# Causal masking of the mLSTM decay weights moved from clamped gaps on the Vector engine to a select after the exponential on the Pool engine, with the constants set up accordingly

A Trainium2 kernel in raw Bass, reviewed for correctness before it was run.

## The reference

~~~python
import jax, jax.numpy as jnp
from jax import lax
import numpy as np
D_MODEL = 2048
BATCH = 1
SEQ = 256
DEPTH = 1
N_MIXERS = 2
EPS = 1e-6
ML_HEADS = 8
ML_DQK = 128
ML_DV = 256
ML_CHUNK = 64
GATE_CAP = 15.0
SW_HEADS = 32
SW_KV_HEADS = 4
SW_HEAD_DIM = 64
SW_WINDOW = 128
SW_BLOCK = 128
D_FF = 5632
CONV_WIDTH = 3
kernel_name = "hybrid_mlstm_swa_convffn_adaln"
def rms_norm(x, eps=EPS):
    xf = x.astype(jnp.float32)
    return (xf * lax.rsqrt(jnp.mean(xf * xf, axis=-1, keepdims=True) + eps)).astype(x.dtype)
def modulation(c, w_mod, b_mod):
    m = jax.nn.silu(c) @ w_mod + b_mod
    return jnp.split(m[:, None, :], 6, axis=-1)
def mlstm_mixer(h, w_in, gate_bias, h_norm, w_out):
    B, S, _ = h.shape
    H, dk, dv, L = ML_HEADS, ML_DQK, ML_DV, ML_CHUNK
    f32 = jnp.float32
    proj = h @ w_in
    q, k, v, o, g = jnp.split(proj, [H * dk, 2 * H * dk, 2 * H * dk + H * dv, 2 * H * dk + 2 * H * dv], axis=-1)
    g = g.astype(f32) + gate_bias.astype(f32)
    g = GATE_CAP * jnp.tanh(g / GATE_CAP)
    i_pre = g[..., :H]
    log_f = jax.nn.log_sigmoid(g[..., H:])
    q = q.reshape(B, S, H, dk).astype(f32)
    k = k.reshape(B, S, H, dk).astype(f32) * (dk ** -0.5)
    v = v.reshape(B, S, H, dv).astype(f32)
    NC = S // L
    def chunks(t):
        t = t.reshape(B, NC, L, H, *t.shape[3:])
        return jnp.moveaxis(t, (1, 3), (0, 2))
    causal = jnp.tril(jnp.ones((L, L), dtype=bool))
    def step(carry, xs):
        C, n, m = carry
        qc, kc, vc, ic, fc = xs
        b = jnp.cumsum(fc, axis=-1)
        dmat = jnp.where(causal, b[..., :, None] - b[..., None, :] + ic[..., None, :], -jnp.inf)
        m_inter = b + m[..., None]
        m_t = jnp.maximum(m_inter, jnp.max(dmat, axis=-1))
        w_inter = jnp.exp(m_inter - m_t)
        p = jnp.exp(dmat - m_t[..., None]) * jnp.einsum('bhtd,bhsd->bhts', qc, kc)
        num = w_inter[..., None] * jnp.einsum('bhtd,bhdv->bhtv', qc, C) + jnp.einsum('bhts,bhsv->bhtv', p, vc)
        den = w_inter * jnp.einsum('bhtd,bhd->bht', qc, n) + jnp.sum(p, axis=-1)
        h_c = num / jnp.maximum(jnp.abs(den), jnp.exp(-m_t))[..., None]
        total = b[..., -1]
        g_s = total[..., None] - b + ic
        m_new = jnp.maximum(total + m, jnp.max(g_s, axis=-1))
        w_s = jnp.exp(g_s - m_new[..., None])
        decay = jnp.exp(total + m - m_new)
        C_new = decay[..., None, None] * C + jnp.einsum('bhs,bhsd,bhsv->bhdv', w_s, kc, vc)
        n_new = decay[..., None] * n + jnp.einsum('bhs,bhsd->bhd', w_s, kc)
        return (C_new, n_new, m_new), h_c
    init = (jnp.zeros((B, H, dk, dv), f32), jnp.zeros((B, H, dk), f32), jnp.zeros((B, H), f32))
    _, hs = lax.scan(step, init, (chunks(q), chunks(k), chunks(v), chunks(i_pre), chunks(log_f)))
    hs = jnp.moveaxis(hs, (0, 2), (1, 3)).reshape(B, S, H, dv)
    hs = rms_norm(hs) * h_norm.astype(f32).reshape(H, dv)
    out = jax.nn.sigmoid(o.astype(f32)) * hs.reshape(B, S, H * dv)
    return out.astype(h.dtype) @ w_out
def swa_mixer(h, w_qkv, q_norm, k_norm, sinks, w_out):
    B, S, _ = h.shape
    Hq, Hk, hd, BLK = SW_HEADS, SW_KV_HEADS, SW_HEAD_DIM, SW_BLOCK
    G = Hq // Hk
    f32 = jnp.float32
    qkv = h @ w_qkv
    q, k, v = jnp.split(qkv, [Hq * hd, Hq * hd + Hk * hd], axis=-1)
    q = rms_norm(q.reshape(B, S, Hk, G, hd)) * q_norm
    k = rms_norm(k.reshape(B, S, Hk, hd)) * k_norm
    v = v.reshape(B, S, Hk, hd)
    NB = S // BLK
    q_blocks = q.reshape(B, NB, BLK, Hk, G, hd).swapaxes(0, 1)
    def band(t):
        tp = jnp.pad(t, ((0, 0), (BLK, 0), (0, 0), (0, 0)))
        tb = tp.reshape(B, NB + 1, BLK, Hk, hd)
        return jnp.concatenate([tb[:, :-1], tb[:, 1:]], axis=2).swapaxes(0, 1)
    r = jnp.arange(2 * BLK)
    i = jnp.arange(BLK)
    rel = BLK + i[:, None] - r[None, :]
    band_mask = (rel >= 0) & (rel < SW_WINDOW)
    scale = hd ** -0.5
    sink_logits = sinks.astype(f32).reshape(Hk, G)[None, :, :, None, None]
    def block_attn(args):
        j, qb, kb, vb = args
        valid = band_mask & (r[None, :] + j * BLK >= BLK)
        s = jnp.einsum('bikgd,brkd->bkgir', qb.astype(f32), kb.astype(f32)) * scale
        s = jnp.where(valid, s, -jnp.inf)
        sink = jnp.broadcast_to(sink_logits, s.shape[:-1] + (1,))
        p = jax.nn.softmax(jnp.concatenate([s, sink], axis=-1), axis=-1)[..., :-1]
        return jnp.einsum('bkgir,brkd->bikgd', p, vb.astype(f32)).astype(qb.dtype)
    out = lax.map(block_attn, (jnp.arange(NB), q_blocks, band(k), band(v)))
    out = out.swapaxes(0, 1).reshape(B, S, Hq * hd)
    return out @ w_out
def conv_ffn(h, w_up, conv_w, conv_b, w_down):
    S = h.shape[1]
    u = h @ w_up
    up = jnp.pad(u, ((0, 0), (CONV_WIDTH - 1, 0), (0, 0)))
    u = sum(up[:, j:j + S] * conv_w[j] for j in range(CONV_WIDTH)) + conv_b
    gate, val = jnp.split(u, 2, axis=-1)
    return (jax.nn.silu(gate) * val) @ w_down
def setup_inputs(seed: int = 0) -> dict:
    key = jax.random.key(seed)
    ks = jax.random.split(key, 24)
    D, F = D_MODEL, D_FF
    H = ML_HEADS
    ml_in = 2 * H * ML_DQK + 2 * H * ML_DV + 2 * H
    sw_in = (SW_HEADS + 2 * SW_KV_HEADS) * SW_HEAD_DIM
    def nrm(k, shape, scale):
        return jax.random.normal(k, shape, jnp.float32) * scale
    f_bias = jnp.linspace(3.0, 6.0, H, dtype=jnp.float32)
    gate_bias = jnp.concatenate([nrm(ks[4], (H,), 0.1), f_bias + nrm(ks[5], (H,), 0.1)])
    return {
        "x": nrm(ks[0], (BATCH, SEQ, D), 1.0),
        "c": nrm(ks[1], (BATCH, D), 1.0),
        "l0_w_mod": nrm(ks[2], (D, 6 * D), 0.5 * D ** -0.5),
        "l0_b_mod": nrm(ks[3], (6 * D,), 0.01),
        "l0_w_in": nrm(ks[6], (D, ml_in), D ** -0.5),
        "l0_gate_bias": gate_bias,
        "l0_h_norm": 1.0 + nrm(ks[7], (H * ML_DV,), 0.02),
        "l0_w_out": nrm(ks[8], (H * ML_DV, D), (H * ML_DV) ** -0.5),
        "l0_w_up": nrm(ks[9], (D, 2 * F), D ** -0.5),
        "l0_conv_w": nrm(ks[10], (CONV_WIDTH, 2 * F), CONV_WIDTH ** -0.5),
        "l0_conv_b": nrm(ks[11], (2 * F,), 0.01),
        "l0_w_down": nrm(ks[12], (F, D), F ** -0.5),
        "l1_w_mod": nrm(ks[13], (D, 6 * D), 0.5 * D ** -0.5),
        "l1_b_mod": nrm(ks[14], (6 * D,), 0.01),
        "l1_w_qkv": nrm(ks[15], (D, sw_in), D ** -0.5),
        "l1_q_norm": 1.0 + nrm(ks[16], (SW_HEAD_DIM,), 0.02),
        "l1_k_norm": 1.0 + nrm(ks[17], (SW_HEAD_DIM,), 0.02),
        "l1_sinks": nrm(ks[18], (SW_HEADS,), 1.0),
        "l1_w_out": nrm(ks[19], (SW_HEADS * SW_HEAD_DIM, D), (SW_HEADS * SW_HEAD_DIM) ** -0.5),
        "l1_w_up": nrm(ks[20], (D, 2 * F), D ** -0.5),
        "l1_conv_w": nrm(ks[21], (CONV_WIDTH, 2 * F), CONV_WIDTH ** -0.5),
        "l1_conv_b": nrm(ks[22], (2 * F,), 0.01),
        "l1_w_down": nrm(ks[23], (F, D), F ** -0.5),
    }
def reference(x, c, l0_w_mod, l0_b_mod, l0_w_in, l0_gate_bias, l0_h_norm, l0_w_out, l0_w_up, l0_conv_w, l0_conv_b, l0_w_down, l1_w_mod, l1_b_mod, l1_w_qkv, l1_q_norm, l1_k_norm, l1_sinks, l1_w_out, l1_w_up, l1_conv_w, l1_conv_b, l1_w_down):
    mod_params = [(l0_w_mod, l0_b_mod), (l1_w_mod, l1_b_mod)]
    ffn_params = [(l0_w_up, l0_conv_w, l0_conv_b, l0_w_down), (l1_w_up, l1_conv_w, l1_conv_b, l1_w_down)]
    for layer in range(DEPTH):
        sh1, sc1, g1, sh2, sc2, g2 = modulation(c, *mod_params[layer])
        hm = rms_norm(x) * (1.0 + sc1) + sh1
        if layer % N_MIXERS == 0:
            y = mlstm_mixer(hm, l0_w_in, l0_gate_bias, l0_h_norm, l0_w_out)
        else:
            y = swa_mixer(hm, l1_w_qkv, l1_q_norm, l1_k_norm, l1_sinks, l1_w_out)
        x = x + g1 * y
        hf = rms_norm(x) * (1.0 + sc2) + sh2
        x = x + g2 * conv_ffn(hf, *ffn_params[layer])
    return x
_drawn_inputs = setup_inputs
def setup_inputs(seed=0):
    import zlib
    import numpy as np
    out = dict(_drawn_inputs(seed))
    spreads = {}
    factors = {'l0_b_mod': 4.938, 'l0_h_norm': 78.974, 'l0_conv_b': 87.613}
    for name, (base, spread) in spreads.items():
        noise = np.random.default_rng([zlib.crc32(name.encode()), seed]).standard_normal(out[name].shape)
        drawn = base * np.exp(spread * noise) if base else spread * noise
        out[name] = __import__('jax').numpy.asarray(drawn.astype(out[name].dtype))
    for name, factor in factors.items():
        out[name] = (out[name] * factor).astype(out[name].dtype)
    return out
~~~

## The kernel before

This version passed the check below.

Parts that the change does not touch are left out, as marked.

~~~python
import concourse.bass as bass
from concourse import mybir
from contextlib import ExitStack
def hybrid_mlstm_convffn_adaln_kernel(nc, x_d, c_d, w_mod, b_mod, w_in, gate_bias, h_norm, w_out,
                                      w_up, conv_w, conv_b, w_down, out_d):
    f32 = mybir.dt.float32
    f32r = mybir.dt.float32r
    ALU = mybir.AluOpType
    ACT = mybir.ActivationFunctionType
    ds = bass.ds
    P = 128
    SEQ, D = x_d.shape[1], x_d.shape[2]
    TB = SEQ // P
    KT = D // P
    H = gate_bias.shape[0] // 2
    DV = h_norm.shape[0] // H
    DK = (w_in.shape[1] - 2 * H * DV - 2 * H) // (2 * H)
    F = w_down.shape[0]
    FT = F // P
    COL_K, COL_V, COL_O, COL_G = H * DK, 2 * H * DK, 2 * H * DK + H * DV, 2 * H * DK + 2 * H * DV
    EPS, GATE_CAP = 1e-6, 15.0
    QUARTER = 512
    UNIT = D
    HALF = UNIT // 2
    MASKED = 1e4
    assert (TB, KT, DK, DV, H) == (2, 16, 128, 256, 8) and FT == 44
    K_FIRST = 6
    PAIRS = (K_FIRST // 2, (KT - K_FIRST) // 2)
    PASS = ([("V", j) for j in range(4)] + [("O", j) for j in range(4)]
            + [("K", 0), ("K", 1), ("Q", 0), ("Q", 1)],
            [("K", 0), ("K", 1), ("Q", 0), ("Q", 1)]
            + [(kind, j) for j in range(4) for kind in "VO"])
    STRIPS = len(PASS[0])
    V_PASS1 = STRIPS * PAIRS[0]
    V_VO = V_PASS1 + 4 * PAIRS[1]
    V_OUT = V_PASS1 + STRIPS * PAIRS[1]
    STRIP_COL = {"K": COL_K, "Q": 0, "V": COL_V, "O": COL_O}
    U_OUT = V_OUT // 2
    CHUNKS = [16, 16, 12]
    U_UP, U_DOWN, u = [], [], U_OUT + 16
    for n in CHUNKS:
        U_UP.append(u)
        U_DOWN.append(u + 2 * n)
        u += 3 * n
    N_UNITS = u
    F_TILE = [0, 16, 32]
    OUT_ORDER = [(0, 0), (0, 1), (0, 2), (1, 0), (1, 1), (1, 2), (0, 3), (1, 3)] \
# ... lines 48 to 50 left out
    MOD_ORDER = [C_SC1, C_SH1, C_G1, C_SC2, C_SH2, C_G2]
    M0_COLS, M1_COLS = K_FIRST * P, (KT - K_FIRST) * P
    MODS_ALONE = 2 * KT
    MOD_SLOT = [V_PASS1 + p for p in (5, 7, 8, 10, 12, 13, 15, 17, 18)] \
# ... lines 55 to 58 left out
    MOD_WIDE = 2 * KT
    WIDE_LOADS = KT // 4
    MOD_LOAD = [V_PASS1 + 5, V_PASS1 + 6] + [max(V_PASS1 + 6, p + 11) for p in MOD_SLOT[:MOD_WIDE]] \
        + [V_OUT + 11, V_OUT + 11] + [max(V_OUT + 11, p + 11) for p in MOD_SLOT[MOD_WIDE:-4]]
    E_SCORES, E_PV, E_HT, E_HEAD = 6, 10, 14, 5
    E_GATE = 19
    ROW_KB = (96, 97, 98, 99, 100, 102, 111, 112)
    KQ_TURN = [PAIRS[1] * (s + 1) + 1 for s in range(4)]
    KQ_COPY = [r + 2 for r in KQ_TURN]
    with ExitStack() as ctx:
        def sem(name):
            return ctx.enter_context(nc.semaphore(name))
        KB = 1024
        BASE = (nc.sbuf_base + 63) // 64 * 64
# ... lines 73 to 81 left out
        g_bc = place("g_bc", [P, D], 96 * KB)
        m_bc = [place(f"m_bc{h}", [P, SEQ], ROW_KB[h] * KB) for h in range(H)]
        x = place("x", [P, TB, D], 104 * KB)
        hm = place("hm", [P, KT, 2, SEQ], 120 * KB, f32r)
# ... lines 86 to 96 left out
        V_END = 168 * KB + 4 * H * TB * (DV + 1)
# ... lines 98 to 101 left out
        rstd_diag = place("rstd_diag", [P, TB, P], 193 * KB)
        tail = V_END + 16 * KB
        c_rows = place("c_rows", [KT, P], 96 * KB)
        hn_rows = place("hn_rows", [KT, P], 96 * KB + 512)
        cv_rows = place("cv_rows", [2 * FT, 4, P], 97 * KB)
        weights = place("weights", [P, 384], 104 * KB)
        probs = place("probs", [P, 384], 104 * KB + 1536)
        gated = place("gated", [P, TB, DV], 107 * KB)
        o_sig = place("o_sig", [P, TB, DV], 109 * KB)
        h_junk = place("h_junk", [P, TB, DV], 113 * KB)
        a_em = place("a_em", [P, 4, H], 115 * KB)
        f_row = place("f_row", [H, SEQ], 113 * KB)
        th_i = place("th_i", [H, SEQ], 114 * KB)
        neg_lf = place("neg_lf", [H, SEQ], 115 * KB)
        neg_b = place("neg_b", [H, SEQ], 116 * KB)
        a_row = place("a_row", [H, SEQ], 117 * KB)
        neg_m = place("neg_m", [H, SEQ], 118 * KB)
        em_row = place("em_row", [H, SEQ], 119 * KB)
        y_acc = place("y_acc", [P, TB, D], 184 * KB)
        conv_gate = place("conv_gate", [P, 2, SEQ], 80 * KB)
        conv_val = place("conv_val", [P, 2, SEQ], 82 * KB)
        act_full = place("act_full", [P, 2, SEQ], 84 * KB)
        up_sum = place("up_sum", [P, 2, SEQ], 86 * KB)
        ident = place("ident", [P, P], tail)
        ones = place("ones", [P, P], tail + 512)
        mask = place("mask", [P, SEQ], tail + KB)
        wg_hi = place("wg_hi", [P, 2 * H * KT], tail + 2 * KB, f32r)
        wg_lo = place("wg_lo", [P, 2 * H * KT], tail + 3 * KB, f32r)
        wg_raw = place("wg_raw", [P, KT, 2 * H], tail + 5 * KB)
        F_ROW0 = 8 * H
        m_row = place("m_row", [H, SEQ], tail + 5 * KB)
        ones_row = place("ones_row", [H, SEQ], tail + 4 * KB)
        y_tmp = place("y_tmp", [P, TB, QUARTER], tail + 2 * KB)
        cT = place("cT", [P, KT], tail + 6144)
        hnT = place("hnT", [P, KT], tail + 6208)
        cvT = place("cvT", [P, 4 * 2 * FT], tail + 6272)
        scale_p = place("scale_p", [P, KT], tail + 7680)
        shift_p = place("shift_p", [P, KT], tail + 7744)
        small = place("small", [P, 14, TB], tail + 7808)
        (ss, ms, rstd, den_sq, h_ss, h_ms, minus_half) = (small[:, n, :] for n in range(7))
        gate_b, gate_b15 = small[0:H, 11, :], small[0:H, 12, :]
        h_scale = small[:, 13, :]
        ps = ctx.enter_context(nc.psum_tensor("ps", [P, 8, 512], f32))
        m_rows_d = nc.dram_tensor("m_rows", [H, SEQ], f32, kind="Internal").ap()
        c_in, hn_in, cv_in, gb_in = sem("c_in"), sem("hn_in"), sem("cv_in"), sem("gb_in")
        sp_began = sem("sp_began")
        x_in = [sem(f"x_in{t}") for t in range(TB)]
        wg_in = sem("wg_in")
        consts_made = sem("consts_made")
        pool_step = sem("pool_step")
        m0_in = [sem(f"m0_in{s}") for s in range(8)]
        m0_used, m0_summed = sem("m0_used"), sem("m0_summed")
# ... lines 154 to 177 left out
        xT_copied = sem("xT_copied")
        ss_summed, eps_set = sem("ss_summed"), sem("eps_set")
        y_last, z_made, diag_made, rstd_row, t_made = (sem("y_last"), sem("z_made"), sem("diag_made"),
                                                       sem("rstd_row"), sem("t_made"))
        hm_hi_made, hm_scaled, hm_made = sem("hm_hi_made"), sem("hm_scaled"), sem("hm_made")
        wg_hi_made, wg_made = sem("wg_hi_made"), sem("wg_made")
        kqT_ready, kqT_copied = sem("kqT_ready"), sem("kqT_copied")
        g_ready, f_copied = sem("g_ready"), sem("f_copied")
        gb_scaled = sem("gb_scaled")
        th_made, ef_made, lf_made = sem("th_made"), sem("ef_made"), sem("lf_made")
        b_made, a_made, m_made, nm_made, em_made = (sem("b_made"), sem("a_made"), sem("m_made"),
                                                    sem("nm_made"), sem("em_made"))
        aem_ready, aem_made = sem("aem_ready"), sem("aem_made")
        g_summed = sem("g_summed")
        g_copied = sem("g_copied")
        low_taken, up_made, conv_done = sem("low_taken"), sem("up_made"), sem("conv_done")
        y_taken, y_seeded = sem("y_taken"), sem("y_seeded")
        m_out, v_ones = sem("m_out"), sem("v_ones")
        m_bc_in = [sem(f"m_bc_in{h}") for h in range(H)]
        scores_made = sem("scores_made")
        gaps_made = sem("gaps_made")
        exp_made, probs_made, pv_done = sem("exp_made"), sem("probs_made"), sem("pv_done")
        den_sq_made, h_ss_made, h_ms_made = sem("den_sq_made"), sem("h_ss_made"), sem("h_ms_made")
        h_scale_made = sem("h_scale_made")
        hT_ready, tanh_made, sig_made = sem("hT_ready"), sem("tanh_made"), sem("sig_made")
        gated_made, o_hi_made, o_made = sem("gated_made"), sem("o_hi_made"), sem("o_made")
        y_scaled = sem("y_scaled")
        x_added = sem("x_added")
        conv_base, tap1_made = sem("conv_base"), sem("tap1_made")
        silu_made, act_hi_made, prod_made = sem("silu_made"), sem("act_hi_made"), sem("prod_made")
        pair_done = sem("pair_done")
        out_stored = sem("out_stored")
        RAW0 = 8
        SUM_BANK = (3, 0)
        def m0_adds(i):
            return (1,) if i % 2 == 0 else (0, 1)
        def m0_added(i):
            return sum(len(m0_adds(j)) for j in range(i + 1)), sum(2 - len(m0_adds(j)) for j in range(i + 1))
        def mod_place(k):
            if MOD_WIDE <= k < 3 * KT:
                j = k - MOD_WIDE
# ... lines 219 to 235 left out
        def bank_heads(n, m, b):
            heads = 2 if PASS[n][m - n * STRIPS][0] in "VO" else 4
            return ps[:, strip_banks(m) + b, :].rearrange("p (h d) -> p h d", h=heads)
        def head_at(e, offset):
            h, rest = divmod(e - offset, E_HEAD)
            return h if rest == 0 and 0 <= h < H else None
        def wait_from_1(engine, semaphore, count):
            if count > 0:
# ... lines 244 to 252 left out
        def _(sp):
# ... lines 254 to 359 left out
                    load_up(1, i, r, 4 * i)
            load_down_chunk(1, 0)
            with sp.Fori(0, CHUNKS[2] // 2) as i:
                for r in range(4):
                    load_up(2, i, r, 4 * i)
            load_down_chunk(2, 0)
            for q in range(4):
                for t in range(TB):
                    sp.wait_ge(x_added, 2 + 2 * (4 + q) + t + 1)
                    sp.dma_start(out_d[0, t * P:(t + 1) * P, q * QUARTER:(q + 1) * QUARTER],
                                 x[:, t, q * QUARTER:(q + 1) * QUARTER]).then_inc(out_stored, 16)
            sp.wait_ge(out_stored, 16 * 4 * TB)
        @block.gpsimd
        def _(pool):
            pool.sem_inc(raw_done, RAW0)
            pool.sem_inc(mod_done, 2)
            pool.sem_inc(y_scaled, 4)
            pool.sem_inc(x_added, 2)
            pool.sem_inc(pair_done, 2)
            nc.gpsimd.memset(ident[:], 0.0).then_inc(pool_step, 1)
            nc.gpsimd.memset(mask[:], 0.0).then_inc(pool_step, 1)
            pool.wait_ge(pool_step, 2)
            nc.gpsimd.affine_select(out=ident[:], in_=ident[:], compare_op=ALU.not_equal, fill=1.0,
                                    base=0, pattern=[[-1, P]], channel_multiplier=1)\
                     .then_inc(consts_made, 1)
            nc.gpsimd.affine_select(out=mask[:, 0:P], in_=mask[:, 0:P], compare_op=ALU.is_ge,
                                    fill=MASKED, base=0, pattern=[[1, P]], channel_multiplier=-1)\
                     .then_inc(consts_made, 1)
            nc.gpsimd.memset(ones[:], 1.0).then_inc(consts_made, 1)
            nc.gpsimd.memset(minus_half, -0.5).then_inc(consts_made, 1)
            def clear_acc(n):
                nc.gpsimd.memset(acc[:, n % 2, :], 0.0).then_inc(acc_cleared, 1)
                pool.wait_ge(acc_cleared, n + 1)
                col = MOD_ORDER[n]
                pool.dma_start(acc[0:1, n % 2, :], b_mod[col:col + D].rearrange("(a n) -> a n", a=1))\
                    .then_inc(acc_ready[n % 2], 16)
            pool.wait_ge(sq_made, TB)
            nc.gpsimd.tensor_scalar(ms, ss, 1.0 / D, EPS, ALU.mult, ALU.add).then_inc(ms_made, 1)
            pool.wait_ge(ms_made, 1)
            nc.gpsimd.tensor_tensor(rstd, ms, minus_half, ALU.pow).then_inc(rstd_made, 1)
            pool.wait_ge(colsum_done, 4)
            clear_acc(2)
            pool.wait_ge(colsum_done, 6)
            clear_acc(3)
            pool.dma_start(wg_raw[:], w_in[:, COL_G:COL_G + 2 * H].rearrange("(k p) n -> p k n", p=P))\
                .then_inc(wg_in, 16)
            pool.wait_ge(wg_in, 16)
            for j in range(4):
                src = wg_raw[:, j // 2 * 8:j // 2 * 8 + 8, j % 2 * H:(j % 2 + 1) * H]
                hi = wg_hi[:, j * 8 * H:(j + 1) * 8 * H].rearrange("p (k h) -> p k h", h=H)
                lo = wg_lo[:, j * 8 * H:(j + 1) * 8 * H].rearrange("p (k h) -> p k h", h=H)
                nc.gpsimd.tensor_copy(hi, src).then_inc(wg_hi_made, 1)
                pool.wait_ge(wg_hi_made, j + 1)
                nc.gpsimd.tensor_tensor(lo, src, hi.bitcast(f32), ALU.subtract).then_inc(wg_made, 1)
            def head(h):
                pool.wait_ge(h_ms_made, 2 * h + 2)
                wait_from_1(pool, gated_made, 2 * h)
                nc.gpsimd.tensor_tensor(h_scale, h_ms, minus_half, ALU.pow).then_inc(h_scale_made, 1)
                pool.wait_ge(tanh_made, h + 1)
                nc.gpsimd.tensor_scalar(o_sig[:], o_sig[:], 0.5, 0.5, ALU.mult, ALU.add)\
                         .then_inc(sig_made, 1)
            nc.gpsimd.memset(v[:, :, :, DV], 1.0).then_inc(v_ones, 1)
            pool.wait_ge(g_ready, 1)
            nc.gpsimd.memset(ones_row[:], 1.0).then_inc(consts_made, 1)
            pool.wait_ge(m_made, 1)
            pool.dma_start(m_rows_d[:, :], m_row[:]).then_inc(m_out, 16)
            pool.wait_ge(m_out, 16)
            for h in range(H):
                pool.dma_start(m_bc[h][:], m_rows_d[h, :].partition_broadcast(P)).then_inc(m_bc_in[h], 16)
            for h in range(5):
                head(h)
            pool.wait_ge(g_summed, 4)
            clear_acc(4)
            for h in range(5, H):
                head(h)
            def add_y(i):
                for t in range(TB):
                    pool.wait_ge(y_scaled, 4 + 2 * i + t + 1)
                    part = x[:, t, ds(i * QUARTER, QUARTER)]
                    nc.gpsimd.tensor_tensor(part, part, y_tmp[:, t, :], ALU.add).then_inc(x_added, 1)
            for t in range(TB):
                pool.wait_ge(x_in[t], 32)
            nc.gpsimd.memset(ss_quarter[:, :, 4], EPS).then_inc(eps_set, 1)
            with pool.Fori(0, 3) as i:
                add_y(i)
            pool.wait_ge(colsum_done, 10)
            clear_acc(5)
            pool.wait_ge(ss_summed, 1)
            nc.gpsimd.tensor_tensor(rstd, ms, minus_half, ALU.pow).then_inc(rstd_made, 1)
            for n, tiles in enumerate(CHUNKS):
                with pool.Fori(0, tiles // 2) as i:
                    for k in range(2):
# ... lines 452 to 454 left out
                        pool.wait_ge(conv_done, 4 * i + 2 * pair + 2)
                        nc.gpsimd.tensor_tensor(act_full[:, k, :], conv_gate[:, k, :],
                                                conv_val[:, k, :], ALU.mult).then_inc(prod_made, 1)
                        pool.wait_ge(prod_made, 2 * i + pair + 1)
                        pool.wait_ge(act_hi_made, 2 * i + pair + 1)
                        nc.gpsimd.tensor_tensor(act_lo[:, part], act_full[:, k, :],
                                                act_hi[:, part].bitcast(f32), ALU.subtract)\
                                 .then_inc(pair_done, 1)
        @block.scalar
        def _(act):
# ... lines 465 to 486 left out
            def normalise(n):
                act.wait_ge(rstd_made, n + 1)
                for t in range(TB):
                    nc.scalar.activation(xn0[:, t, :], x[:, t, :], ACT.Copy,
                                         scale=rstd[:, t:t + 1]).then_inc(xn_made, 1)
            def copy_xT0():
                for g in range(KT // 2):
# ... lines 494 to 497 left out
            def modulate_hi(n, first, last):
                for k in range(first, last):
                    nc.scalar.activation(hm_hi[:, k, :], xnT[:, k, :], ACT.Identity,
                                         bias=shift_p[:, k:k + 1], scale=scale_p[:, k:k + 1])\
                             .then_inc(hm_hi_made, 1)
            nc.scalar.preload_act_table(ACT.Silu)
# ... lines 504 to 528 left out
            def scale_shift(n, count, src, out, plus_one):
                act.wait_ge(colsum_done, count)
                if plus_one:
                    nc.scalar.activation(out, src, ACT.Copy, bias=1.0).then_inc(sc_made, 1)
                else:
                    nc.scalar.activation(out, src, ACT.Copy).then_inc(sc_made, 1)
# ... lines 535 to 602 left out
            def attend(e):
                if e == 0:
                    act.wait_ge(g_ready, 1)
                    nc.scalar.activation(f_row[:], ps[F_ROW0:F_ROW0 + H, 2, 0:SEQ], ACT.Copy)\
                             .then_inc(f_copied, 1)
                    act.wait_ge(gb_scaled, 1)
                    nc.scalar.activation(th_i[:], ps[0:H, 2, 0:SEQ], ACT.Tanh, bias=gate_b15[:, 0:1],
                                         scale=1.0 / GATE_CAP).then_inc(th_made, 1)
                    act.wait_ge(f_copied, 1)
                    nc.scalar.activation(f_row[:], f_row[:], ACT.Tanh, bias=gate_b15[:, 1:2],
                                         scale=1.0 / GATE_CAP).then_inc(th_made, 1)
                    nc.scalar.preload_act_table_set("natural_log_exp_and_others")
                if e == 1:
                    act.wait_ge(th_made, 2)
                    nc.scalar.activation(f_row[:], f_row[:], ACT.Exp, scale=-GATE_CAP)\
                             .then_inc(ef_made, 1)
                    act.wait_ge(ef_made, 1)
                    act.wait_ge(consts_made, 5)
                    nc.scalar.activation(neg_lf[:], f_row[:], ACT.Ln, bias=ones_row[:, 0:1])\
                             .then_inc(lf_made, 1)
                if e == 2:
                    act.wait_ge(nm_made, 1)
                    nc.scalar.activation(em_row[:], neg_m[:], ACT.Exp).then_inc(em_made, 1)
                if e == 4:
                    nc.scalar.preload_act_table_set("exp_and_others")
                    act.wait_ge(aem_ready, 1)
                    nc.scalar.activation(a_em[:, 0:2, :].rearrange("p a h -> p (a h)"), ps[:, 0, 0:2 * H],
                                         ACT.Copy).then_inc(aem_made, 1)
                    nc.scalar.activation(a_em[:, 2:4, :].rearrange("p a h -> p (a h)"),
                                         ps[:, 0, 2 * H:4 * H], ACT.Square, scale=EPS ** 0.5)\
                             .then_inc(aem_made, 1)
                h = head_at(e, E_PV + 2)
                if h is not None:
                    act.wait_ge(evac1, 2 * (4 + 2 * (h // 2) + 2))
                    wait_from_1(act, gated_made, 2 * h)
                    nc.scalar.activation(o_sig[:], o_acc[:, h, :, :], ACT.Tanh, scale=0.5)\
                             .then_inc(tanh_made, 1)
                h = head_at(e, E_SCORES + 1)
                if h is not None:
                    if h == 0:
                        act.wait_ge(aem_made, 2)
                    wait_from_1(act, probs_made, h)
                    act.wait_ge(m_bc_in[h], 16)
                    nc.scalar.activation(weights[:, P:SEQ], m_bc[h][:, P:SEQ], ACT.Exp,
                                         bias=a_em[:, 0, h:h + 1], scale=-1.0).then_inc(exp_made, 1)
                    act.wait_ge(gaps_made, 2 * h + 2)
                    own = weights[:].rearrange("p (b t) -> p b t", b=3)[:, 0:3:2, :]
                    nc.scalar.activation(own, own, ACT.Exp, scale=-1.0).then_inc(exp_made, 1)
                h = head_at(e, E_PV + 1)
                if h is not None:
                    act.wait_ge(pv_done, h + 1)
                    wait_from_1(act, h_ms_made, 2 * h)
                    nc.scalar.activation(den_sq, ps[:, 2:4, DV], ACT.Square, scale=EPS ** 0.5)\
                             .then_inc(den_sq_made, 1)
                    for t in range(TB):
                        nc.scalar.activation(h_junk[:, t, :], ps[:, 2 + t, 0:DV], ACT.Square,
                                             scale=float(DV) ** -0.5, accum_out=h_ss[:, t:t + 1])\
                                 .then_inc(h_ss_made, 1)
                h = head_at(e, E_HT + 1)
                if h is not None:
                    act.wait_ge(hT_ready, h + 1)
                    for j in range(2):
                        nc.scalar.activation(o_hi[:, (2 * h + j) * SEQ:(2 * h + j + 1) * SEQ],
                                             ps[:, 0, j * SEQ:(j + 1) * SEQ], ACT.Copy,
                                             scale=hnT[:, 2 * h + j:2 * h + j + 1])\
                                 .then_inc(o_hi_made, 1)
                b, rest = divmod(e - E_GATE - 1, E_HEAD)
                if rest == 0 and 0 <= b < 4:
                    act.wait_ge(gaps_made, (4, 8, 10, 12)[b])
                    act.wait_ge(exp_made, (4, 8, 10, 12)[b])
                    copy_g_bc(b, b + 1, 1)
            for p in range(V_VO, V_OUT):
                slot_hi(p)
                if (p - V_VO) % PAIRS[1] == 0:
                    take_strip(STRIPS + 4 + (p - V_VO) // PAIRS[1] - 1)
                if p - V_PASS1 in KQ_COPY:
                    copy_kqT(KQ_COPY.index(p - V_PASS1))
                attend(p - V_VO)
            def squares(q, t):
                act.wait_ge(x_added, 2 + 2 * q + t + 1)
                if q:
                    act.wait_ge(sq_made, TB + 2 * (q - 1) + t + 1)
                nc.scalar.activation(sq_junk[:, t * QUARTER:(t + 1) * QUARTER],
                                     x[:, t, q * QUARTER:(q + 1) * QUARTER], ACT.Square,
                                     scale=float(D) ** -0.5, accum_out=ss_quarter[:, t, q:q + 1])\
                         .then_inc(sq_made, 1)
            def take_z(q):
                act.wait_ge(xT_ready, KT // 2 + q + 1)
                if q == 2:
                    act.wait_ge(mod_done, 2 + 3 * KT)
                for j in range(4):
                    k = 4 * q + j
                    nc.scalar.activation(xnT[:, k, :],
                                         ps[:, 2 + j // 2, (j % 2) * SEQ:(j % 2 + 1) * SEQ],
                                         ACT.Copy, scale=scale_p[:, k:k + 1]).then_inc(z_made, 1)
            for f in range(33):
                if f == 31:
# ... lines 700 to 719 left out
            for k in range(KT):
                act.wait_ge(t_made, k + 1)
                nc.scalar.activation(hm_hi[:, k, :], xnT[:, k, :], ACT.Identity,
                                     bias=shift_p[:, k:k + 1]).then_inc(hm_hi_made, 1)
            def take_y(n, q):
                if n:
# ... lines 726 to 739 left out
            for n, tiles in enumerate(CHUNKS):
                with act.Fori(0, tiles // 2) as i:
                    for r in range(4):
# ... lines 743 to 759 left out
                        nc.scalar.activation(dst, up_sum[:, r % 2, :], ACT.Identity,
                                             bias=cvT[:, ds(col + 3 * 2 * FT, 1)],
                                             scale=cvT[:, ds(col + 2 * 2 * FT, 1)])\
                                 .then_inc(conv_base, 1)
                groups = tiles // 4
# ... lines 765 to 785 left out
        def _(dve):
            def split_lo(v, plus=0):
# ... lines 788 to 790 left out
                nc.vector.tensor_tensor(w_lo[:, v % 4, :],
                                        raw[:, v // 2 % 4, (v % 2) * HALF:(v % 2 + 1) * HALF],
                                        w_hi[:, v % 4, :].bitcast(f32), ALU.subtract)\
                         .then_inc(raw_done, 1)
            def add_mod(m, tile, plus=0):
# ... lines 796 to 827 left out
            def modulate_lo(n, first, last):
                for k in range(first, last):
# ... lines 830 to 834 left out
                    nc.vector.tensor_tensor(hm_lo[:, k, :], xnT[:, k, :],
                                            hm_hi[:, k, :].bitcast(f32), ALU.subtract)\
                             .then_inc(hm_made, 1)
            for n in range(2):
                nc.vector.memset(acc[:, n, :], 0.0).then_inc(acc_cleared, 1)
            dve.wait_ge(gb_in, 32)
            nc.vector.tensor_scalar(gate_b15, gate_b, 1.0 / GATE_CAP, None, ALU.mult)\
                     .then_inc(gb_scaled, 1)
            dve.wait_ge(params_made, 1)
# ... lines 844 to 865 left out
                k = K_FIRST + 4 + 2 * (p - V_PASS1)
                if k < KT:
                    modulate_lo(0, k, k + 2)
                add_due_mods(p)
            def attend(e):
                if e == 1:
                    dve.wait_ge(lf_made, 1)
                    dve.wait_ge(consts_made, 5)
                    nc.vector.tensor_tensor_scan(neg_b[:], ones_row[:], neg_lf[:], 0.0, ALU.mult,
                                                 ALU.add).then_inc(b_made, 1)
                    dve.wait_ge(b_made, 1)
                    nc.vector.scalar_tensor_tensor(out=a_row[:], in0=th_i[:], scalar=GATE_CAP,
                                                   in1=neg_b[:], op0=ALU.mult, op1=ALU.add)\
                             .then_inc(a_made, 1)
                    dve.wait_ge(a_made, 1)
                    nc.vector.tensor_tensor_scan(m_row[:], a_row[:], a_row[:], 0.0, ALU.max, ALU.max)\
                             .then_inc(m_made, 1)
                    dve.wait_ge(m_made, 1)
                    nc.vector.tensor_tensor(neg_m[:], neg_b[:], m_row[:], ALU.subtract)\
                             .then_inc(nm_made, 1)
                h = head_at(e, E_SCORES + 1)
                if h is not None:
                    if h == 0:
                        dve.wait_ge(aem_made, 2)
                    dve.wait_ge(m_bc_in[h], 16)
                    wait_from_1(dve, probs_made, h)
                    nc.vector.scalar_tensor_tensor(out=weights[:, 0:P], in0=m_bc[h][:, 0:P],
                                                   scalar=a_em[:, 0, h:h + 1], in1=mask[:, 0:P],
                                                   op0=ALU.subtract, op1=ALU.max)\
                             .then_inc(gaps_made, 1)
                    nc.vector.scalar_tensor_tensor(out=weights[:, SEQ:SEQ + P], in0=m_bc[h][:, P:SEQ],
                                                   scalar=a_em[:, 1, h:h + 1], in1=mask[:, 0:P],
                                                   op0=ALU.subtract, op1=ALU.max)\
                             .then_inc(gaps_made, 1)
                h = head_at(e, E_SCORES + 2)
                if h is not None:
                    dve.wait_ge(exp_made, 2 * h + 2)
                    dve.wait_ge(scores_made, h + 1)
                    wait_from_1(dve, pv_done, h)
                    nc.vector.scalar_tensor_tensor(out=probs[:], in0=ps[:, 1, 0:SEQ + P],
                                                   scalar=float(DK) ** -0.5, in1=weights[:],
                                                   op0=ALU.mult, op1=ALU.mult).then_inc(probs_made, 1)
                h = head_at(e, E_PV + 2)
                if h is not None:
                    dve.wait_ge(den_sq_made, h + 1)
                    dve.wait_ge(h_ss_made, 2 * h + 2)
                    wait_from_1(dve, h_scale_made, h)
                    for t in range(TB):
                        nc.vector.scalar_tensor_tensor(out=h_ms[:, t:t + 1], in0=den_sq[:, t:t + 1],
                                                       scalar=a_em[:, 2 + t, h:h + 1],
                                                       in1=h_ss[:, t:t + 1], op0=ALU.max, op1=ALU.add)\
                                 .then_inc(h_ms_made, 1)
                h = head_at(e, E_PV + 3)
                if h is not None:
                    dve.wait_ge(h_scale_made, h + 1)
                    dve.wait_ge(sig_made, h + 1)
                    wait_from_1(dve, hT_ready, h)
                    for t in range(TB):
                        nc.vector.scalar_tensor_tensor(out=gated[:, t, :], in0=ps[:, 2 + t, 0:DV],
                                                       scalar=h_scale[:, t:t + 1], in1=o_sig[:, t, :],
                                                       op0=ALU.mult, op1=ALU.mult)\
                                 .then_inc(gated_made, 1)
                h = head_at(e, E_HT + 1)
                if h is not None:
                    dve.wait_ge(o_hi_made, 2 * h + 2)
                    for j in range(2):
                        k = 2 * h + j
                        nc.vector.scalar_tensor_tensor(out=o_lo[:, k * SEQ:(k + 1) * SEQ],
                                                       in0=ps[:, 0, j * SEQ:(j + 1) * SEQ],
                                                       scalar=hnT[:, k:k + 1],
                                                       in1=o_hi[:, k * SEQ:(k + 1) * SEQ].bitcast(f32),
                                                       op0=ALU.mult, op1=ALU.subtract)\
                                 .then_inc(o_made, 1)
            for p in range(V_VO, V_OUT):
# ... lines 940 to 990 left out
            for t in range(TB):
                nc.vector.tensor_scalar(rstd_diag[:, t, :], ident[:], rstd[:, t:t + 1], None, ALU.mult)\
                         .then_inc(diag_made, 1)
            split_lo(V_OUT + 34)
# ... lines 995 to 998 left out
            def shift_lo(k):
                dve.wait_ge(hm_hi_made, KT + k + 1)
                nc.vector.scalar_tensor_tensor(out=hm_lo[:, k, :], in0=xnT[:, k, :],
                                               scalar=shift_p[:, k:k + 1], in1=hm_hi[:, k, :].bitcast(f32),
                                               op0=ALU.add, op1=ALU.subtract).then_inc(hm_made, 1)
            dve.wait_ge(rstd_row, 1)
            dve.wait_ge(sc_made, 6)
# ... lines 1006 to 1060 left out
        def _(pe):
# ... lines 1062 to 1155 left out
            def column_sums(n, bank, first, last_k, start=True):
                for k in range(first, last_k):
                    last = mm(ps[:, bank, k:k + 1], acc[:, n % 2, k * P:(k + 1) * P],
                              ones[:, 0:1], start=start, stop=True, skip_group_check=not start)
                last.then_inc(colsum_done, 1)
            def gate_row(n, b, bank):
                mm(ps[:, bank, :], ones[:], acc[:, n % 2, b * QUARTER:(b + 1) * QUARTER],
                   start=True, stop=True).then_inc(g_summed, 1)
            def transpose_x0():
                pe.wait_ge(xn_made, TB)
                for g in range(KT // 2):
# ... lines 1167 to 1173 left out
                    last.then_inc(xT_ready, 1)
            pe.wait_ge(consts_made, 4)
            pe.wait_ge(silu_c, 1)
            nc.tensor.transpose(ps[:, 0, 0:KT], c_rows[:], ident[0:KT, 0:KT]).then_inc(params_T, 1)
# ... lines 1178 to 1220 left out
            for k in range(KT):
# ... lines 1222 to 1225 left out
                last = mm(out, lo, hm_hi[:, k, :], start=False, stop=(k == KT - 1))
            last.then_inc(g_ready, 1)
            def attend(e):
                if e == 3:
# ... lines 1230 to 1237 left out
                    last.then_inc(aem_ready, 1)
                h = head_at(e, E_HT)
                if h is not None:
                    pe.wait_ge(gated_made, 2 * h + 2)
                    if h == 0:
                        pe.wait_ge(aem_made, 2)
                    else:
                        pe.wait_ge(o_made, 2 * h)
# ... lines 1246 to 1249 left out
                    last.then_inc(hT_ready, 1)
                h = head_at(e, E_PV)
                if h is not None:
                    pe.wait_ge(probs_made, h + 1)
                    pe.wait_ge(evac1, 2 * (4 + 2 * (h // 2) + 1))
                    wait_from_1(pe, gated_made, 2 * h)
# ... lines 1256 to 1262 left out
                if rest == 0 and 0 <= b < 4:
                    pe.wait_ge(mod_done, 2 + KT)
                    pe.wait_ge(probs_made, b + 3)
                    gate_row(2, b, 1)
                h = head_at(e, E_SCORES)
                if h is not None:
                    if h == 0:
                        pe.wait_ge(kqT_copied, 8)
                    wait_from_1(pe, probs_made, h)
                    if 3 <= h <= 6:
                        pe.wait_ge(g_copied, h - 2)
# ... lines 1274 to 1371 left out
_INS = ["x", "c", "l0_w_mod", "l0_b_mod", "l0_w_in", "l0_gate_bias", "l0_h_norm", "l0_w_out",
        "l0_w_up", "l0_conv_w", "l0_conv_b", "l0_w_down"]
def kernel(**inputs):
# ... lines 1375 to 1380 left out
    for name in _INS:
        a = _np.ascontiguousarray(inputs[name])
        arrays[f"in_{name}_dram"] = a
        args.append(nc.dram_tensor(f"in_{name}_dram", a.shape, _mybir.dt.from_np(a.dtype),
                                   kind="ExternalInput").ap())
    shape = inputs["x"].shape
    args.append(nc.dram_tensor("out_0_dram", shape, _mybir.dt.float32, kind="ExternalOutput").ap())
# ... lines 1388 to 1391 left out
~~~

## The change

The mask table and the two Vector instructions per head that built the clamped gaps are removed. The Scalar engine now exponentiates `a - m` straight from `m_bc` into `weights`. The Pool engine then zeroes the entries above the diagonal of both diagonal blocks with one `affine_select` per head. This relieves the Vector engine and frees the mask's space, and `ones_row` is now filled with the other constants at the start.

~~~diff
--- before.py
+++ after.py
@@ -21,9 +21,8 @@
     EPS, GATE_CAP = 1e-6, 15.0
     QUARTER = 512
     UNIT = D
     HALF = UNIT // 2
-    MASKED = 1e4
     assert (TB, KT, DK, DV, H) == (2, 16, 128, 256, 8) and FT == 44
     K_FIRST = 6
     PAIRS = (K_FIRST // 2, (KT - K_FIRST) // 2)
     PASS = ([("V", j) for j in range(4)] + [("O", j) for j in range(4)]
@@ -123,9 +122,8 @@
         act_full = place("act_full", [P, 2, SEQ], 84 * KB)
         up_sum = place("up_sum", [P, 2, SEQ], 86 * KB)
         ident = place("ident", [P, P], tail)
         ones = place("ones", [P, P], tail + 512)
-        mask = place("mask", [P, SEQ], tail + KB)
         wg_hi = place("wg_hi", [P, 2 * H * KT], tail + 2 * KB, f32r)
         wg_lo = place("wg_lo", [P, 2 * H * KT], tail + 3 * KB, f32r)
         wg_raw = place("wg_raw", [P, KT, 2 * H], tail + 5 * KB)
         F_ROW0 = 8 * H
@@ -194,9 +192,9 @@
         y_taken, y_seeded = sem("y_taken"), sem("y_seeded")
         m_out, v_ones = sem("m_out"), sem("v_ones")
         m_bc_in = [sem(f"m_bc_in{h}") for h in range(H)]
         scores_made = sem("scores_made")
-        gaps_made = sem("gaps_made")
+        masked = sem("masked")
         exp_made, probs_made, pv_done = sem("exp_made"), sem("probs_made"), sem("pv_done")
         den_sq_made, h_ss_made, h_ms_made = sem("den_sq_made"), sem("h_ss_made"), sem("h_ms_made")
         h_scale_made = sem("h_scale_made")
         hT_ready, tanh_made, sig_made = sem("hT_ready"), sem("tanh_made"), sem("sig_made")
@@ -376,17 +374,14 @@
             pool.sem_inc(y_scaled, 4)
             pool.sem_inc(x_added, 2)
             pool.sem_inc(pair_done, 2)
             nc.gpsimd.memset(ident[:], 0.0).then_inc(pool_step, 1)
-            nc.gpsimd.memset(mask[:], 0.0).then_inc(pool_step, 1)
-            pool.wait_ge(pool_step, 2)
+            pool.wait_ge(pool_step, 1)
             nc.gpsimd.affine_select(out=ident[:], in_=ident[:], compare_op=ALU.not_equal, fill=1.0,
                                     base=0, pattern=[[-1, P]], channel_multiplier=1)\
                      .then_inc(consts_made, 1)
-            nc.gpsimd.affine_select(out=mask[:, 0:P], in_=mask[:, 0:P], compare_op=ALU.is_ge,
-                                    fill=MASKED, base=0, pattern=[[1, P]], channel_multiplier=-1)\
-                     .then_inc(consts_made, 1)
             nc.gpsimd.memset(ones[:], 1.0).then_inc(consts_made, 1)
+            nc.gpsimd.memset(ones_row[:], 1.0).then_inc(consts_made, 1)
             nc.gpsimd.memset(minus_half, -0.5).then_inc(consts_made, 1)
             def clear_acc(n):
                 nc.gpsimd.memset(acc[:, n % 2, :], 0.0).then_inc(acc_cleared, 1)
                 pool.wait_ge(acc_cleared, n + 1)
@@ -410,23 +405,30 @@
                 lo = wg_lo[:, j * 8 * H:(j + 1) * 8 * H].rearrange("p (k h) -> p k h", h=H)
                 nc.gpsimd.tensor_copy(hi, src).then_inc(wg_hi_made, 1)
                 pool.wait_ge(wg_hi_made, j + 1)
                 nc.gpsimd.tensor_tensor(lo, src, hi.bitcast(f32), ALU.subtract).then_inc(wg_made, 1)
+            def mask(h):
+                pool.wait_ge(exp_made, 2 * h + 2)
+                own = weights[:].rearrange("p (b t) -> p b t", b=3)[:, 0:3:2, :]
+                nc.gpsimd.affine_select(out=own, in_=own, compare_op=ALU.is_ge, fill=0.0, base=0,
+                                        pattern=[[0, 2], [1, P]], channel_multiplier=-1)\
+                         .then_inc(masked, 1)
             def head(h):
                 pool.wait_ge(h_ms_made, 2 * h + 2)
                 wait_from_1(pool, gated_made, 2 * h)
                 nc.gpsimd.tensor_tensor(h_scale, h_ms, minus_half, ALU.pow).then_inc(h_scale_made, 1)
                 pool.wait_ge(tanh_made, h + 1)
                 nc.gpsimd.tensor_scalar(o_sig[:], o_sig[:], 0.5, 0.5, ALU.mult, ALU.add)\
                          .then_inc(sig_made, 1)
+                if h + 1 < H:
+                    mask(h + 1)
             nc.gpsimd.memset(v[:, :, :, DV], 1.0).then_inc(v_ones, 1)
-            pool.wait_ge(g_ready, 1)
-            nc.gpsimd.memset(ones_row[:], 1.0).then_inc(consts_made, 1)
             pool.wait_ge(m_made, 1)
             pool.dma_start(m_rows_d[:, :], m_row[:]).then_inc(m_out, 16)
             pool.wait_ge(m_out, 16)
             for h in range(H):
                 pool.dma_start(m_bc[h][:], m_rows_d[h, :].partition_broadcast(P)).then_inc(m_bc_in[h], 16)
+            mask(0)
             for h in range(5):
                 head(h)
             pool.wait_ge(g_summed, 4)
             clear_acc(4)
@@ -642,13 +644,12 @@
                     if h == 0:
                         act.wait_ge(aem_made, 2)
                     wait_from_1(act, probs_made, h)
                     act.wait_ge(m_bc_in[h], 16)
-                    nc.scalar.activation(weights[:, P:SEQ], m_bc[h][:, P:SEQ], ACT.Exp,
+                    nc.scalar.activation(weights[:, 0:SEQ], m_bc[h][:], ACT.Exp,
                                          bias=a_em[:, 0, h:h + 1], scale=-1.0).then_inc(exp_made, 1)
-                    act.wait_ge(gaps_made, 2 * h + 2)
-                    own = weights[:].rearrange("p (b t) -> p b t", b=3)[:, 0:3:2, :]
-                    nc.scalar.activation(own, own, ACT.Exp, scale=-1.0).then_inc(exp_made, 1)
+                    nc.scalar.activation(weights[:, SEQ:SEQ + P], m_bc[h][:, P:SEQ], ACT.Exp,
+                                         bias=a_em[:, 1, h:h + 1], scale=-1.0).then_inc(exp_made, 1)
                 h = head_at(e, E_PV + 1)
                 if h is not None:
                     act.wait_ge(pv_done, h + 1)
                     wait_from_1(act, h_ms_made, 2 * h)
@@ -667,9 +668,8 @@
                                              scale=hnT[:, 2 * h + j:2 * h + j + 1])\
                                  .then_inc(o_hi_made, 1)
                 b, rest = divmod(e - E_GATE - 1, E_HEAD)
                 if rest == 0 and 0 <= b < 4:
-                    act.wait_ge(gaps_made, (4, 8, 10, 12)[b])
                     act.wait_ge(exp_made, (4, 8, 10, 12)[b])
                     copy_g_bc(b, b + 1, 1)
             for p in range(V_VO, V_OUT):
                 slot_hi(p)
@@ -882,25 +882,11 @@
                              .then_inc(m_made, 1)
                     dve.wait_ge(m_made, 1)
                     nc.vector.tensor_tensor(neg_m[:], neg_b[:], m_row[:], ALU.subtract)\
                              .then_inc(nm_made, 1)
-                h = head_at(e, E_SCORES + 1)
-                if h is not None:
-                    if h == 0:
-                        dve.wait_ge(aem_made, 2)
-                    dve.wait_ge(m_bc_in[h], 16)
-                    wait_from_1(dve, probs_made, h)
-                    nc.vector.scalar_tensor_tensor(out=weights[:, 0:P], in0=m_bc[h][:, 0:P],
-                                                   scalar=a_em[:, 0, h:h + 1], in1=mask[:, 0:P],
-                                                   op0=ALU.subtract, op1=ALU.max)\
-                             .then_inc(gaps_made, 1)
-                    nc.vector.scalar_tensor_tensor(out=weights[:, SEQ:SEQ + P], in0=m_bc[h][:, P:SEQ],
-                                                   scalar=a_em[:, 1, h:h + 1], in1=mask[:, 0:P],
-                                                   op0=ALU.subtract, op1=ALU.max)\
-                             .then_inc(gaps_made, 1)
                 h = head_at(e, E_SCORES + 2)
                 if h is not None:
-                    dve.wait_ge(exp_made, 2 * h + 2)
+                    dve.wait_ge(masked, h + 1)
                     dve.wait_ge(scores_made, h + 1)
                     wait_from_1(dve, pv_done, h)
                     nc.vector.scalar_tensor_tensor(out=probs[:], in0=ps[:, 1, 0:SEQ + P],
                                                    scalar=float(DK) ** -0.5, in1=weights[:],
~~~

## The check

The check is the build for the chip, then a run in the instruction-level simulator with its race detector on. The run must end, and the outputs must be finite and agree with the reference within bounds. The ways it can end:

A. it passes
B. a data race: two accesses to the same memory (SBUF, PSUM or DRAM) that nothing orders, a PSUM bank conflict among them
C. a semaphore race: a wait that different increments can meet, or an increment or clear that is not ordered with a wait and can change what the wait sees
D. deadlock or hang: instructions wait on each other for ever, whether the build finds the cycle, the simulator stops, or the run times out
E. NaN or inf turns up in an output or on the way
F. wrong values: finite, but they differ from the reference by more than the check allows
G. a read of memory that was never written or still holds another tile's data, or an access out of bounds
H. the build refuses the kernel: no space, an operand or instruction that the hardware rules do not allow, or a check of the builder such as low-precision accumulation
I. the chip stops the program with an error

## The review, before the run

**Constants and `consts_made` (least trusted).** Before the change, Pool raised this semaphore five times:
- the `ident` select
- the `mask` select
- `ones`
- `minus_half`
- the late `ones_row` memset after `g_ready`

After the change the raises are the `ident` select, `ones`, `ones_row` and `minus_half`, which makes four. The mask's increment is gone, and the one on `ones_row` only moved.

`pe.wait_ge(consts_made, 4)` is still met. But in `attend(1)` the Scalar engine keeps `act.wait_ge(consts_made, 5)` before the `Ln`. The Vector engine keeps `dve.wait_ge(consts_made, 5)` before the `neg_b` scan. Neither line lies in a hunk. The hunk offsets agree with that: +2 up to the Scalar exp hunk, and 0 up to the Vector hunk, so nothing else was edited in between.

A fifth increment in hidden code is unlikely. Pool's block is shown but for three lines in the FFN loop. An unordered increment from another engine would have made the old wait for 4 ambiguous, yet that version passed the race detector.

With a ceiling of 4, the chain is as follows:
- The Vector engine stops before `b_made`, so `a_made`, `m_made` and `nm_made` never come.
- Pool stops at `pool.wait_ge(m_made, 1)` and never sends `m_bc`.
- The Scalar engine stops before `lf_made`.
- The Tensor engine then lacks gate rows and probabilities, and SP stalls on buffers that are never freed.

**Early `ones_row`.** It occupies `tail + 4 KB` to `tail + 5 KB`. `wg_lo` ends at 4 KB and `wg_raw` starts at 5 KB. `y_tmp` covers the space, but only after attention. No visible early tenant conflicts.

**`weights`.** The Scalar engine writes it after `wait_from_1(act, probs_made, h)`. Pool selects after `exp_made >= 2h + 2`, which both exps of head h must reach. The Vector engine reads after `masked >= h + 1`, and `probs_made` closes the loop. The order is complete, with 8 masks for 8 heads.

**`m_bc` against `g_bc`.** Only the Scalar engine reads `m_bc` now. The waits on `exp_made` of 4, 8, 10, 12 cover heads 0–1, 2–3, 4 and 5, whose rows lie in the four 2 KB quarters. Dropping the `gaps_made` wait is safe.

**Pool's order.** `mask(h + 1)` follows `head(h)`.
- The exp for head h+1 falls at e = 12 + 5h, after the tanh for head h in the same Scalar step.
- The probabilities for h+1 are due at 13 + 5h, and nothing `head(h)` needs comes later than 12 + 5h.
- `clear_acc(4)` waits for four gate rows, the last needing `probs_made >= 6`. `mask(5)` at the end of `head(4)` allows that.

There is no cycle here.

**Layout.** `own` is [128, 2, 128] with blocks 0 and 2 of `weights`. The pattern `[[0, 2], [1, P]]` with channel multiplier -1 keeps t - s >= 0, the old mask's orientation. The first exp covers block 0 of s against all 256 t, and the second covers block 1 against t in 128..255. Both biases are the right columns of `a_em`. Pool touches SBUF only.

**Numerics.** The exp is now evaluated above the diagonal, where `a - m` can be positive. Forget biases of 3 to 6 give about 0.08 or less of decay per step, so 128 steps and a few units of input gate reach about 15. exp(15) is about 3e6, far from fp32 overflow. The select replaces it with 0.0 rather than multiplying, so nothing leaks. The lost clamp at 0 matters only by rounding, since m is the running maximum.

**Names.** The visible uses of `mask` as a tile and of `gaps_made` are all gone. A hidden one would fail the build, which is unlikely.

Chances: A 2%, B 1%, C 1%, D 93%, E 0.5%, F 0.5%, G 0.5%, H 1%, I 0.5%.

Forecast: D.

## The result

The version deadlocked.

~~~text
DeadlockException: Deadlock detected!
simulate(): machine quiescent with 6 timeline(s) still parked — deadlock:
  core 0 I-1571: parked on SemWait { wait: SyncWait { sync_type: semaphore, id: 108, ant_name: Some("consts_made"), wait_mode: sem_ge_imm, wait_value: Some(5), wait_reg: None }, receive_overhead_ns: 8 }
  core 0 I-1573: parked on DeviceAcquire { device: Engine { engine: Activation, component: WAIT_STAGE }, role: OTHER, parts: DeviceParts { mask: 65535, mode: 0 } }
  core 0 I-3121: parked on SemWait { wait: SyncWait { sync_type: semaphore, id: 182, ant_name: Some("lf_made"), wait_mode: sem_ge_imm, wait_value: Some(1), wait_reg: None }, receive_overhead_ns: 11 }
  core 0 I-403: parked on SemWait { wait: SyncWait { sync_type: semaphore, id: 146, ant_name: Some("mod_done"), wait_mode: sem_ge_imm, wait_value: Some(13), wait_reg: None }, receive_overhead_ns: 0 }
  core 0 I-5370: parked on SemWait { wait: SyncWait { sync_type: semaphore, id: 187, ant_name: Some("em_made"), wait_mode: sem_ge_imm, wait_value: Some(1), wait_reg: None }, receive_overhead_ns: 12 }
  core 0 I-999: parked on SemWait { wait: SyncWait { sync_type: semaphore, id: 185, ant_name: Some("m_made"), wait_mode: sem_ge_imm, wait_value: Some(1), wait_reg: None }, receive_overhead_ns: 8 }
  The program has branches, so an instruction said to be still to come may never run.
  Core 0: ACT is stuck at I-1571 (Activation, kernel.py:623): consts_made (Sem108) is 4 and must be >= 5. Everything found on this core that adds to it has run; PL I-970 (Memset, kernel.py:384) is the last in program order.
  Core 0: DVE is stuck at I-3121 (EventSemaphore, just before kernel.py:874): lf_made (Sem182) is 0 and must be >= 1. ACT I-1571 (Activation, kernel.py:623) would add 1, but ACT is stuck at it.
  Core 0: SP is stuck at I-403 (EventSemaphore, just before kernel.py:267): mod_done (Sem146) is 12 and must be >= 13. DVE I-3132 (TensorScalarPtr, kernel.py:802) would add 1, but comes 6 instructions after I-3121, where DVE is stuck; 39 more instructions would add to it.
  Core 0: PE is stuck at I-5370 (EventSemaphore, just before kernel.py:1222): em_made (Sem187) is 0 and must be >= 1. ACT I-1576 (Activation, kernel.py:627) would add 1, but comes 3 instructions after I-1571, where ACT is stuck.
  Core 0: PL is stuck at I-999 (DMACopy, kernel.py:426): m_made (Sem185) is 0 and must be >= 1. DVE I-3126 (TensorScalarPtr, kernel.py:881) would add 1, but comes 3 instructions after I-3121, where DVE is stuck.
~~~

## The repair

A later version passed the same check. Against the failing version:

~~~diff
--- before.py
+++ after.py
@@ -613,19 +613,19 @@
                     act.wait_ge(f_copied, 1)
                     nc.scalar.activation(f_row[:], f_row[:], ACT.Tanh, bias=gate_b15[:, 1:2],
                                          scale=1.0 / GATE_CAP).then_inc(th_made, 1)
                     nc.scalar.preload_act_table_set("natural_log_exp_and_others")
                 if e == 1:
                     act.wait_ge(th_made, 2)
                     nc.scalar.activation(f_row[:], f_row[:], ACT.Exp, scale=-GATE_CAP)\
                              .then_inc(ef_made, 1)
                     act.wait_ge(ef_made, 1)
-                    act.wait_ge(consts_made, 5)
+                    act.wait_ge(consts_made, 4)
                     nc.scalar.activation(neg_lf[:], f_row[:], ACT.Ln, bias=ones_row[:, 0:1])\
                              .then_inc(lf_made, 1)
                 if e == 2:
                     act.wait_ge(nm_made, 1)
                     nc.scalar.activation(em_row[:], neg_m[:], ACT.Exp).then_inc(em_made, 1)
                 if e == 4:
                     nc.scalar.preload_act_table_set("exp_and_others")
                     act.wait_ge(aem_ready, 1)
                     nc.scalar.activation(a_em[:, 0:2, :].rearrange("p a h -> p (a h)"), ps[:, 0, 0:2 * H],
@@ -864,19 +864,19 @@
             for p in range(V_PASS1, V_VO):
                 split_lo(p + 3)
                 k = K_FIRST + 4 + 2 * (p - V_PASS1)
                 if k < KT:
                     modulate_lo(0, k, k + 2)
                 add_due_mods(p)
             def attend(e):
                 if e == 1:
                     dve.wait_ge(lf_made, 1)
-                    dve.wait_ge(consts_made, 5)
+                    dve.wait_ge(consts_made, 4)
                     nc.vector.tensor_tensor_scan(neg_b[:], ones_row[:], neg_lf[:], 0.0, ALU.mult,
                                                  ALU.add).then_inc(b_made, 1)
                     dve.wait_ge(b_made, 1)
                     nc.vector.scalar_tensor_tensor(out=a_row[:], in0=th_i[:], scalar=GATE_CAP,
                                                    in1=neg_b[:], op0=ALU.mult, op1=ALU.add)\
                              .then_inc(a_made, 1)
                     dve.wait_ge(a_made, 1)
                     nc.vector.tensor_tensor_scan(m_row[:], a_row[:], a_row[:], 0.0, ALU.max, ALU.max)\
                              .then_inc(m_made, 1)
~~~

## Which parts matter

Each of these was run through the same check:

- only the part of the repair at lines 622 to 622 (from `act.wait_ge(consts_made, 5)`) of the failing version: deadlocked, as before
- only the part of the repair at lines 873 to 873 (from `dve.wait_ge(consts_made, 5)`) of the failing version: deadlocked, as before

## Why

**The fault.** Pool raises `consts_made` one time fewer than two engines wait for. Before the change there were five increments, all on Pool:
- the `ident` select
- the `mask` select
- the `ones` memset
- the `minus_half` memset
- the `ones_row` memset, placed late, after `pool.wait_ge(g_ready, 1)`

The Tensor engine's early wait asked for 4, the constants made at the start. `act.wait_ge(consts_made, 5)` and `dve.wait_ge(consts_made, 5)` asked for all five, so that `ones_row` was filled before it was read.

The change deletes the `mask` select together with its increment, and moves the `ones_row` memset into the early group. The total falls to 4. `pe.wait_ge(consts_made, 4)` is still met, because the moved `ones_row` increment takes the place of the deleted one. The two waits for 5 were left as they were.

**How the message comes about.** The code order is this.
- Pool's four increments stand at the start of its block. Its `pool.wait_ge(m_made, 1)` comes later, before the `m_rows_d` DMA.
- In the Scalar engine's `attend`, under `e == 1`, the `Exp` raises `ef_made`. Then come the wait for 5, the `Ln` and its `lf_made`. The `em_row` exponential follows under `e == 2`.
- In the Vector engine's `attend`, under `e == 1`, `dve.wait_ge(lf_made, 1)` comes first. Then come its own wait for 5 and the instructions that raise `b_made`, `a_made`, `m_made` and `nm_made`.

Pool's increments run and the count stops at 4. The Scalar engine parks at the `Ln`: "consts_made (Sem108) is 4 and must be >= 5. Everything found on this core that adds to it has run". There is no cycle at this root, since no instruction is left that would add the fifth.

The others follow. The Vector engine parks on `lf_made`. Pool parks on `m_made`, which the Vector engine would raise. The Tensor engine parks on `em_made`, which the Scalar engine would raise. SP parks on `mod_done` at 12 of 13, whose next increment lies 6 instructions past the Vector engine's stop. The sixth parked timeline, I-1573, is waiting to acquire the Scalar engine's wait stage.

**The repair.** Both changed lines lower the wait from 5 to 4, and both are needed. Changing only line 622 still deadlocked. By the code, the Scalar engine then raises `lf_made`, and the Vector engine passes that wait and meets its own wait for 5. Changing only line 873 still deadlocked, since the Scalar engine never raises `lf_made`. The messages of those two runs are not printed, so where each stopped is read from the code.

This is a cure and does not merely silence the check. Four is now the full count and `ones_row` is one of the four. A count of 4 therefore still means that `ones_row` has been filled, whatever order the four finish in.

The repair touches nothing else. The `affine_select` in `mask(h)`, the `masked` semaphore, the two direct exponentials and the early place of `ones_row` all stand unchanged in the version that passed, so none of them had to change for the check to pass.

**Not settled.** SP's wait near line 267 and the Tensor engine's `em_made` wait stand in lines left out. Their place in the chain rests on the tool's message.

## On a chip

Very likely yes: no instruction raises the semaphore to 5, so the kernel would hang until the execution timeout. This rests on the code and on the Trainium skill's page "Debugging Trainium Hangs", which lists unsatisfiable semaphore waits among the usual causes of kernel hangs; not run on a chip.

## The review in hindsight

The review was right in cause and letter. The deciding step was to list the raisers of `consts_made` before and after and compare the total with every waiter: "the one on `ones_row` only moved". It then noticed that neither wait for 5 lay in a hunk, and used the hunk offsets to check that nothing between had been edited. It also judged a hidden fifth increment unlikely, by noting that Pool's block is almost wholly printed and by arguing from the old wait for 4, which an unordered raiser on another engine would have made ambiguous.

The chain it drew for the Scalar engine, the Vector engine and Pool matches the message. Its account of the Tensor engine was loose: "lacks gate rows and probabilities" names no semaphore. The tool shows that engine parked on `em_made`. The printed `em_row` activation under `e == 2`, with its `then_inc(em_made, 1)`, stands after the blocked `Ln`, so that semaphore could have been named as one that never rises. This does not affect the forecast.

## What to carry to other kernels

When a change deletes or moves an instruction that raises a counting semaphore, total the increments again and compare the total with every wait on that semaphore, on every engine. A moved increment can keep an early wait for a smaller count satisfied while a later wait for the full count can no longer be met. Correct all such waits together: here each of the two corrected alone still deadlocked.
